# A change to a kernel

A Trainium2 kernel in raw Bass. Each change is traced through the code before it is run; then its result is given, and at the end why.

## The inputs

From the reference program:

~~~python
D_MODEL = 1024
BATCH = 1
SEQ = 1024
DEPTH = 2
DEC_BATCH = 8
DEC_SEQ = 8
PAST_LEN = 4096
PAGE_SIZE = 128
N_A = DEPTH // 2
N_B = DEPTH - N_A
CONV_W = 31
E_A = 2 * D_MODEL
HEAD_DIM = 64
N_HEADS = D_MODEL // HEAD_DIM
E_B = N_HEADS * HEAD_DIM
PLE_DIM = 256
Q_BLOCK = 128
F_BIAS_INIT = 3.0
EPS = 1e-6
kernel_name = 'yoco_conformer_fox_decode_step'
_drawn_inputs = setup_inputs
def setup_inputs(seed: int = 0) -> dict:
    key = jax.random.key(seed)
    ks = jax.random.split(key, 32)
    n_pages = PAST_LEN // PAGE_SIZE
    n_used = DEC_BATCH * n_pages
    n_pool = n_used + max(1, n_used // 4)
    f32 = jnp.float32
    def nrm(k, shape, scale):
        return jax.random.normal(k, shape, f32) * scale
    perm = jax.random.permutation(ks[0], n_pool)
    page_table = perm[:n_used].reshape(DEC_BATCH, n_pages).astype(jnp.int32)
    return {
        'x_prompt': nrm(ks[1], (BATCH, SEQ, D_MODEL), 1.0),
        'x_sample': nrm(ks[2], (DEC_BATCH, DEC_SEQ, D_MODEL), 1.0),
        'state_conv': nrm(ks[3], (N_A, DEC_BATCH, CONV_W - 1, E_A), 1.0),
        'cache_k': nrm(ks[4], (n_pool, PAGE_SIZE, N_HEADS, HEAD_DIM), 1.0),
        'cache_v': nrm(ks[5], (n_pool, PAGE_SIZE, N_HEADS, HEAD_DIM), 1.0),
        'cache_logf': jax.nn.log_sigmoid(F_BIAS_INIT + nrm(ks[6], (n_pool, PAGE_SIZE, N_HEADS), 1.0)),
        'page_table': page_table,
        'p_prompt': nrm(ks[7], (DEPTH, BATCH, SEQ, PLE_DIM), 1.0),
        'p_sample': nrm(ks[8], (DEPTH, DEC_BATCH, DEC_SEQ, PLE_DIM), 1.0),
        'a_norm': 1.0 + nrm(ks[9], (N_A, D_MODEL), 0.02),
        'a_w_in': nrm(ks[10], (N_A, D_MODEL, 3 * E_A), D_MODEL ** -0.5),
        'a_conv_w': nrm(ks[11], (N_A, CONV_W, E_A), CONV_W ** -0.5),
        'a_conv_b': nrm(ks[12], (N_A, E_A), 0.02),
        'a_ln_g': 1.0 + nrm(ks[13], (N_A, E_A), 0.02),
        'a_ln_b': nrm(ks[14], (N_A, E_A), 0.02),
        'a_w_out': nrm(ks[15], (N_A, E_A, D_MODEL), E_A ** -0.5),
        'kv_norm': 1.0 + nrm(ks[16], (D_MODEL,), 0.02),
        'kv_w': nrm(ks[17], (D_MODEL, 2 * E_B + N_HEADS), D_MODEL ** -0.5),
        'kv_k_norm': 1.0 + nrm(ks[18], (HEAD_DIM,), 0.02),
        'kv_f_bias': F_BIAS_INIT + nrm(ks[19], (N_HEADS,), 0.1),
        'b_norm': 1.0 + nrm(ks[20], (N_B, D_MODEL), 0.02),
        'b_w_q': nrm(ks[21], (N_B, D_MODEL, 2 * E_B), D_MODEL ** -0.5),
        'b_q_norm': 1.0 + nrm(ks[22], (N_B, HEAD_DIM), 0.02),
        'b_w_out': nrm(ks[23], (N_B, E_B, D_MODEL), E_B ** -0.5),
        'ple_w': nrm(ks[24], (DEPTH, PLE_DIM, D_MODEL), PLE_DIM ** -0.5),
        'ple_gate_w': nrm(ks[25], (DEPTH, D_MODEL, D_MODEL), D_MODEL ** -0.5),
    }
def setup_inputs(seed=0):
    import zlib
    import numpy as np
    out = dict(_drawn_inputs(seed))
    spreads = {}
    factors = {'cache_logf': 3.185,
     'a_conv_b': 4.768,
     'a_ln_g': 7.443,
     'a_ln_b': 8.0,
     'kv_norm': 2.84,
     'kv_k_norm': 2.833,
     'b_norm': 8.0,
     'b_q_norm': 8.0}
    for name, (base, spread) in spreads.items():
        noise = np.random.default_rng([zlib.crc32(name.encode()), seed]).standard_normal(out[name].shape)
        drawn = base * np.exp(spread * noise) if base else spread * noise
        out[name] = __import__('jax').numpy.asarray(drawn.astype(out[name].dtype))
    for name, factor in factors.items():
        out[name] = (out[name] * factor).astype(out[name].dtype)
    return out
~~~

## The kernel

This version passes the check below. Parts that the changes do not touch are left out, as marked.

~~~python
from contextlib import ExitStack
import concourse.bass as bass
from concourse import mybir
F32 = mybir.dt.float32
F32R = mybir.dt.float32r
BF16 = mybir.dt.bfloat16
I32 = mybir.dt.int32
ALU = mybir.AluOpType
ACT = mybir.ActivationFunctionType
AX_X = mybir.AxisListType.X
ds = bass.ds
P = 128
D = 1024
KD = D // P
SEQ = 1024
DB, DS = 8, 8
RS = DB * DS
# ... lines 18 to 23 left out
H, HD = 16, 64
PAIRS = H // 2
# ... lines 26 to 31 left out
NQ = SEQ // P
# ... lines 33 to 38 left out
U_CONV, U_OUT, U_PLE, U_K, U_V, U_F, U_Q, U_Z, U_TAIL = 0, 48, 64, 72, 80, 88, 89, 97, 105
# ... lines 40 to 42 left out
TILE = 4352
def atleast(eng, sem, value):
    if not isinstance(value, int) or value > 0:
        eng.wait_ge(sem, value)
def flat(ap):
    return ap.rearrange("p a n -> p (a n)")
def build(nc, xT, pT, wA, wO, wP, wB, wW, cw, est, cst, fcon, bcon, ck, cv, clf, ptab,
          yT, cpT, csT, kT, vR, lfT):
    zT = nc.dram_tensor("zT_scr", (NCH, P, R), F32, kind="Internal").ap()
    qT = nc.dram_tensor("qT_scr", (PAIRS, P, R), F32, kind="Internal").ap()
    gT = nc.dram_tensor("gT_scr", (PAIRS, P, R), F32, kind="Internal").ap()
    lfG = nc.dram_tensor("lfG_scr", (DB * H, PAST), F32, kind="Internal").ap()
# ... lines 55 to 60 stand in the diff
        class Map:
            def __init__(self, at):
                self.at = at
            def __call__(self, name, shape, dt=F32):
                n = 2 if dt == BF16 else 4
                for s in shape[1:]:
                    n *= s
                t = nc.alloc_sbuf_tensor_at(name, shape, dt, offset=self.at)
                self.at += (n + 31) // 32 * 32
                assert self.at <= sbuf_end, (name, self.at, sbuf_end)
                return t
        def sem(name):
            return ctx.enter_context(nc.semaphore(name))
        PS = ctx.enter_context(nc.psum_tensor("PS", [P, 8, 512], F32))
# ... lines 75 to 77 left out
        FCON = m("FCON", [P, 3, P])
        IDENT, ONES, BONES = FCON[:, 0, :], FCON[:, 1, :], FCON[:, 2, :]
# ... lines 80 to 89 left out
        HH = m("HH", [P, KD, R], F32R)
        HL = m("HL", [P, KD, R], F32R)
        at_c = m.at
        CC = m("CC", [P, NCH, R])
# ... lines 94 to 96 left out
        WL = [m(f"WL{s}", [P, SLOT], F32R) for s in range(2)]
# ... lines 98 to 118 left out
        PL = m("PL", [P, 2, R], F32R)
# ... lines 120 to 130 left out
        KN = m("KN", [P, R])
# ... lines 132 to 134 left out
        PB = [m(f"PB{s}", [P, 3, 512], BF16) for s in range(2)]
        assert m.at <= at_r
# ... lines 137 to 142 stand in the diff
        SMP = [m(f"SMP{s}", [P, 1]) for s in range(2)]
        RIP = [m(f"RIP{s}", [P, 1]) for s in range(2)]
# ... lines 145 to 147 left out
        QD = m("QD", [P, PAIRS, 32])
        OE = m("OE", [P, 2 * HD])
        assert m.at <= at_h
        m = Map(at_h)
        KV = [m(f"KV{s}", [P, GP, D]) for s in range(4)]
        PP = [m("PP0", [P, SEQ])]
        m = Map(at_c)
        SC = m("SC", [P, PAST + P])
        PT = [m(f"PT{s}", [P, SEQ]) for s in range(2)]
        PP.append(m("PP1", [P, SEQ]))
        OD = m("OD", [P, 4 * HD])
        assert m.at <= at_c + 7 * TILE
        m = Map(at_c + 7 * TILE)
        CB = m("CB", [96, PAST + RS], BF16)
# ... lines 162 to 183 stand in the diff
        WOF.append(Map(at_c)("WOF7", [P, D]))
        YS = Map(at_c + 7 * TILE)("YS", [RS, D])
        ZSM = Map(at_c + 8 * TILE)("ZSM", [P, PAIRS, RS])
        s_con, s_pt = sem("con_in"), sem("ptab_in")
        s_xin = [sem(f"xin{k}") for k in range(KD)]
        s_raw = [sem(f"raw_in{s}") for s in range(2)]
        s_hi, s_lo, s_unit = sem("whi"), sem("wlo"), sem("unit_done")
        s_sq0, s_st0, s_sd0, s_rc0 = sem("sq0"), sem("stat0"), sem("sd0"), sem("rstd0")
        s_t0, s_hh, s_h = sem("h_f32"), sem("h_hi"), sem("h_lo")
        s_est = [sem(f"est_in{s}") for s in range(2)]
        s_pad, s_u, s_zst, s_cst = (sem(x) for x in ("pad", "u", "z_out", "state_out"))
        s_prod, s_add, s_tap, s_c, s_csum = (sem(x) for x in ("prod", "add", "tap", "conv", "csum"))
        s_slot, s_eva = sem("slot_mm"), sem("slot_copied")
        s_mmu, s_mu, s_xc, s_sq1, s_var, s_sd1, s_rc1 = (
            sem(x) for x in ("mu_mm", "mu", "xc", "sq1", "var_mm", "sd1", "rstd1"))
        s_sqp = sem("sq1_pairs")
        s_t1, s_y1, s_m, s_mh, s_ml = (sem(x) for x in ("lnx", "lny", "m_f32", "m_hi", "m_lo"))
        s_z1 = [sem(f"z_in{s}") for s in range(2)]
        s_x1in, s_x1 = sem("x_in2"), sem("x1")
        s_xh, s_xl, s_prin, s_ph, s_pl = (sem(x) for x in ("x_hi", "x_lo", "p_in", "p_hi", "p_lo"))
        s_gate, s_sgp, s_t2, s_x2, s_sq2, s_ss2, s_st2, s_sd2, s_rc2 = (
            sem(x) for x in ("gate_mm", "gate_sig", "ple_prod", "x2", "sq2", "sumsq2", "stat2", "sd2", "rstd2"))
        s_g, s_gh, s_gl = sem("hkv_f32"), sem("hkv_hi"), sem("hkv_lo")
        s_kc, s_sq3, s_n, s_rs, s_rc, s_kn, s_kst = (
            sem(x) for x in ("kvq_copy", "sq3", "norm_mm", "norm_sd", "norm_rstd", "normed", "kq_out"))
        s_tr, s_vr, s_vst, s_zc = (sem(x) for x in ("v_transposed", "v_rows", "v_out", "z_silu"))
        s_gst = [sem(f"g_out{s}") for s in range(2)]
# ... lines 211 to 217 stand in the diff
        s_s, s_mx, s_nm, s_p, s_ri, s_pn, s_trp, s_ev, s_pv, s_o, s_ou, s_po = (
            sem(x) for x in ("scores", "row_max", "neg_max", "exp", "rinv", "probs", "p_transposed", "pt",
                             "pv", "o", "out_mm", "out_added"))
        s_dd, s_qn, s_sc, s_dmx, s_gmx, s_gm, s_ex, s_td, s_dv, s_rd, s_ridn, s_od, s_oe, s_oe2, s_to, s_os = (
            sem(x) for x in ("pages_used", "new_scores", "sc_copied", "group_max", "dec_max", "dec_neg_max", "dec_exp",
                             "d_transposed", "ptd", "dec_sum", "dec_rinv", "dec_o", "dec_o_heads", "dec_o_dup",
                             "dec_o_t", "dec_o_done"))
        s_zsm = sem("silu_z_in")
        s_wof, s_oz, s_ys, s_yc, s_yt, s_y = (
            sem(x) for x in ("wof_in", "oz", "ys_mm", "ys", "ys_t", "x3"))
        s_zero, s_braw, s_m4, s_end = sem("zero"), sem("braw_in"), sem("m4_in"), sem("y_out")
        block = ctx.enter_context(nc.Block())
        def paired(eng, n, body):
            for i in (0, 1):
                body(i, i, 0)
            with eng.Fori(1, n // 2 - 1) as i:
                body(2 * i, 0, i)
                body(2 * i + 1, 1, i)
            for i in (n - 2, n - 1):
                body(i, i % 2, i // 2)
        def at(t, i):
            return t[i] if isinstance(i, int) else t[ds(i, 1)].rearrange("x a b -> (x a) b")
# ... lines 240 to 255 left out
        SLOT_BANK = ((0, 1, 2), (3, 4, 0), (1, 2, 3))
# ... lines 257 to 261 left out
        order = (0, 7, 1, 6, 2, 5, 3, 4)
# ... lines 263 to 267 left out
        def started(b):
            return not (isinstance(b, int) and b == 0)
# ... lines 270 to 277 left out
        def _(sp):
            def raw(u, src, s, n=KD * P):
                atleast(sp, s_lo, u - 1)
                sp.dma_start(RAW[s][:, 0:n], src).then_inc(s_raw[s], 16)
# ... lines 282 to 332 left out
            def ple_loads(l, u0):
                with sp.Fori(0, KD // 2) as i:
                    for s in range(2):
                        raw(u0 + 2 * i + s, at(wP[l], 2 * i + s), (u0 + s) % 2, SLOT)
            ple_loads(0, U_PLE)
            for u in range(U_K, U_K + 2):
                raw(u, wB[u - U_K], u % 2)
# ... lines 340 to 349 stand in the diff
                    for kk in range(GP):
                        page = sp.value_load(PTAB[0:1, ds(NPG * b + GP * (t % NG) + kk, 1)], min_val=0,
# ... lines 352 to 354 left out
                        sp.dma_start(KV[t % 4][:, kk, :], at(ck if t < NG else cv, page)).then_inc(s_kv[t % 4], 16)
# ... lines 356 to 358 left out
            sp.wait_ge(s_ou, 16 * DB - 15)
# ... lines 360 to 364 left out
        def group(pe, st, s, xh, xl, nk, ready=None, first=True, last=True, off=0, base=0):
            for k in range(nk):
# ... lines 367 to 369 left out
                for r, (a, b) in enumerate(RCH):
# ... lines 371 to 373 left out
                    mm = pe.matmul(out, WL[s][:, kk], xh[:, k, a:b], start=False, stop=last and k == nk - 1)
            return mm
        def colsum(pe, st, src, first=True, last=True, w=None):
            for r, (a, b) in enumerate(RCH):
                mm = pe.matmul(bank(st, r)[:, 0:b - a], ONES if w is None else w, src[:, a:b], start=first, stop=last)
            return mm
        @block.tensor
        def _(pe):
# ... lines 382 to 385 left out
            def chunk(n, s, i):
                first = isinstance(n, int) and n == 0
                for kind in range(3):
                    w = (s + kind) % 2
                    pe.wait_ge(s_lo, 3 * n + kind + 1)
                    for r, (a, b) in enumerate(RCH):
# ... lines 392 to 396 left out
                        for k in range(KD):
# ... lines 398 to 402 left out
                            mm = pe.matmul(out, WL[w][:, kk], HH[:, k, a:b], start=False, stop=k == KD - 1)
# ... lines 404 to 493 left out
            def att_step(b, par, bh):
                real = not (isinstance(b, int) and b == DB)
                for t in range(16 if real else 1):
                    if real and t > NG:
                        decode_transpose(b, t - NG)
                    if real:
                        scores(b, t, par, bh)
                    if started(b) or t > 0:
                        prompt_transpose(b, t)
                    if t == 0 and started(b):
                        prompt_pv(b - 1, NQ - 1)
                    if real and t < NG:
                        decode_scores(b, t)
                    if t == 0 and started(b):
                        pe.wait_ge(s_oe2, b)
                        pe.wait_ge(s_ev, evacs(b, -1))
                        pe.transpose(PS[:, 6, 0:P], OE[:], IDENT).then_inc(s_to, 1)
                    if real and t > NG:
                        decode_pv(b, t)
                    if started(b) and real:
                        out_product(b, t, par, bh)
                    if real and t >= 2 and t % 2 == 0:
                        prompt_pv(b, t // 2 - 1)
                    if real and t == NG - 1:
                        new_scores(b)
                    if real and t == NG:
                        pe.wait_ge(s_ex, 9 * b + 1)
                        atleast(pe, s_os, b)
                        pe.wait_ge(s_ev, evacs(b, t - 1))
                        pe.transpose(PS[:, 6, 0:P], SC[:, PAST:PAST + P], IDENT).then_inc(s_td, 1)
                        decode_transpose(b, 0)
                        decode_pv(b, t)
# ... lines 526 to 533 stand in the diff
                    out = PS[:, 2 * hl + c, :]
                    pe.matmul(out[:, 0:e - a], BCON[0:96, B_SP + P * hl:B_SP + P * hl + P], CP[par][:, a:e],
                              start=True, stop=False)
# ... lines 537 to 544 stand in the diff
                pe.wait_ge(s_pn, 16 * b + t)
                nb = order[tp // 2] + 1
                for c in range((nb + 3) // 4):
# ... lines 548 to 557 left out
                    for k in range(4 * c, min(nb, 4 * c + 4)):
                        mm = pe.transpose(PS[:, 5 + c, P * (k % 4):P * (k % 4) + P],
                                          PP[tp % 2][:, P * k:P * k + P], IDENT)
                    mm.then_inc(s_trp, 1)
            def decode_scores(b, t):
# ... lines 563 to 570 left out
                for x in range(2):
                    for j in range(4):
                        p = 2 * j + x
                        mm = pe.matmul(PS[32 * j:32 * j + 32, 4, :], QD[:, p, :], KV[t % 4][:, :, P * p:P * p + P],
                                       start=False, stop=x == 1)
                mm.then_inc(s_dd, 1)
            def new_scores(b):
                pe.wait_ge(s_sc, 9 * b + NG)
                out = PS[:, 4, 0:RS]
                pe.matmul(out, BCON[0:96, B_SD:B_SD + P], CB[:, PAST:PAST + RS], start=True, stop=False)
                mn = slice(B_MN + RS * b, B_MN + RS * b + RS) if isinstance(b, int) else ds(B_MN + RS * b, RS)
                pe.matmul(out, BCON[:, B_ID:B_ID + P], BCON[:, mn], start=False, stop=False)
                for x in range(2):
                    for j in range(4):
                        p = 2 * j + x
                        mm = pe.matmul(PS[32 * j:32 * j + 32, 4, 0:RS], QD[:, p, :], KNW[:, p, :],
# ... lines 587 to 601 stand in the diff
                pe.wait_ge(s_dv, 9 * b + j + 1)
                pe.wait_ge(s_ev, evacs(b, NG + j - (2 if j else 1)))
                for kk in range(GP):
                    mm = pe.transpose(PS[:, 6, P * kk:P * kk + P], SC[:, 512 * j + P * kk:512 * j + P * kk + P], IDENT)
                mm.then_inc(s_td, 1)
            def decode_pv(b, t):
# ... lines 608 to 612 left out
                for kk in range(GP):
                    for g in range(4):
                        mm = pe.matmul(PS[32 * g:32 * g + 32, 4, 0:4 * HD], PTD[j % 2][:, kk, 32 * g:32 * g + 32],
# ... lines 616 to 621 left out
                mm.then_inc(s_dd, 1)
            def prompt_pv(b, i):
# ... lines 624 to 627 left out
                for k in range(order[i] + 1):
                    for hl in range(2):
                        mm = pe.matmul(PS[HD * hl:HD * hl + HD, 7, 0:P], VP[:, k, HD * hl:HD * hl + HD],
                                       PT[hl][:, P * k:P * k + P], start=k == 0, stop=k == order[i])
                mm.then_inc(s_pv, 1)
# ... lines 633 to 635 left out
            pe.wait_ge(s_zc, PAIRS)
            steps(pe, att_step)
# ... lines 638 to 650 stand in the diff
                pe.wait_ge(s_wof, 16 * PAIRS)
                for c in range(2):
                    mm = pe.matmul(PS[0:RS, c, :], OS[:, p, :], WOF[p][:, 512 * c:512 * c + 512], start=p == 0,
                                   stop=p == PAIRS - 1)
            mm.then_inc(s_ys, 1)
            pe.wait_ge(s_yc, 1)
            for k in range(KD):
                mm = pe.transpose(PS[:, 2, RS * k:RS * k + RS], YS[:, P * k:P * k + P], FCON[0:RS, 0, 0:RS])
            mm.then_inc(s_yt, 1)
# ... lines 660 to 662 left out
        def _(act):
            def hi(u, half_u, s, n=KD * P, conv=False):
# ... lines 665 to 685 left out
            def sigmoid_b(n, s, fills, r):
# ... lines 687 to 689 left out
                for dst, x, y, dec in u_place(UX[s], r):
                    src = PS[:, SLOT_BANK[0][r], x:y]
# ... lines 692 to 816 left out
            def h_hi(base):
                for k in range(KD):
                    act.wait_ge(s_g, base + k + 1)
                    act.activation(GH[:, k, :], (KN, SQ3)[k % 2][:], ACT.Copy).then_inc(s_gh, 1)
# ... lines 821 to 825 left out
            def norm(p, keys=True):
                act.wait_ge(s_n, p + 1)
                atleast(act, s_kn, p)
                scale, eps = (1.0 / HD, C_EPS) if keys else (1.0, C_EPQ)
# ... lines 830 to 832 left out
                g.then_inc(s_rs, 1)
            def square3(p, s, copies):
# ... lines 835 to 843 stand in the diff
                square3(m, s, m + 1)
            def v_unit(m, s, i):
# ... lines 846 to 851 stand in the diff
                if isinstance(m, int) and m == 0:
                    norm(PAIRS - 1)
            def q_unit(m, s, i):
                hi_next(U_Q, s, i)
                if isinstance(m, int) and m < 2:
# ... lines 857 to 862 stand in the diff
                square3(PAIRS + m, s, 2 * PAIRS + m + 1)
            def z_unit(m, s, i):
                if not (isinstance(m, int) and m == PAIRS - 1):
# ... lines 866 to 871 stand in the diff
                for r, (a, b) in enumerate(RCH):
                    g = act.activation(KC[s][:, a:b], bank(1 - s, r)[:, 0:b - a], ACT.Silu)
# ... lines 874 to 891 left out
            def att_step(b, par, bh):
                real = not (isinstance(b, int) and b == DB)
                for t in range(16 if real else 1):
                    item, hl = order[t // 2], t % 2
                    if real and t > NG:
                        decode_keys_first(b, t)
                    if t == NG:
                        act.wait_ge(s_qn, b + 1)
                        act.activation(SC[:, PAST:PAST + RS], PS[:, 4, 0:RS], ACT.Copy).then_inc(s_sc, 1)
                    if started(b) or t > 0:
                        tp = (t - 1) % 16
                        bb = b if t else b - 1
                        n = P * (order[tp // 2] + 1)
                        atleast(act, s_pv, NQ * bb + tp // 2)
                        for c in range((n + 511) // 512):
                            a, e = 512 * c, min(n, 512 * c + 512)
                            act.wait_ge(s_trp, evacs(bb, tp, c))
                            act.activation(PT[tp % 2][:, a:e], PS[:, 5 + c, 0:e - a], ACT.Copy).then_inc(s_ev, 1)
                    if not real:
                        continue
                    n = P * (item + 1)
                    act.wait_ge(s_nm, 16 * b + t + 1)
                    atleast(act, s_trp, evacs(b, t - 2) if started(b) or t > 1 else 0)
                    act.activation(PP[hl][:, 0:n], PS[:, 2 * hl:2 * hl + 2, :].rearrange("p a n -> p (a n)")[:, 0:n],
                                   ACT.Exp, bias=NMX[hl][:], accum_out=SMP[hl][:]).then_inc(s_p, 1)
                    if t < NG:
                        if isinstance(b, int) and b == t == 0:
                            for s in range(2):
                                act.wait_ge(s_gst[s], 16 * PAIRS // 2)
                        act.wait_ge(s_dd, 16 * b + t + 1)
                        atleast(act, s_td, 9 * b)
                        act.activation(SC[:, 512 * t:512 * t + 512], PS[:, 4, :], ACT.Copy).then_inc(s_sc, 1)
                        continue
                    j = t - NG
                    if j == 0:
                        act.wait_ge(s_gm, b + 1)
                        atleast(act, s_rd, b)
                        dec_exp(NG)
                        dec_exp(0)
                        act.wait_ge(s_td, 9 * b + 1)
                        atleast(act, s_dd, 16 * b)
                        act.activation(PTN[:], PS[0:RS, 6, 0:P], ACT.Copy).then_inc(s_dv, 1)
                    if j < NG - 1:
                        dec_exp(j + 1)
                    if j == 0:
                        decode_keys_first(b, t)
# ... lines 938 to 962 left out
        def _(pool):
            def lo(u, s, n=KD * P):
# ... lines 965 to 989 left out
            def csum(n):
                pool.wait_ge(s_c, n + 1)
                pool.wait_ge(s_csum, n + 1)
                src = tile(CC, n)
# ... lines 994 to 1025 left out
            def p_lo(l):
                for j in range(2):
                    pool.wait_ge(s_ph, 2 * l + j + 1)
                    pool.tensor_tensor(PL[:, j, :], PR[:, j, :], PH[:, j, :].bitcast(F32),
                                       ALU.subtract).then_inc(s_pl, 1)
            def ple(l, u0):
# ... lines 1032 to 1038 left out
                        add2(m - 1)
                paired(pool, KD, unit)
            lo(U_PLE, 0, SLOT)
# ... lines 1042 to 1050 stand in the diff
                pool.dma_start(vR[0:SEQ, cols].rearrange("(c p) n -> p c n", p=P), VR[:, 0:SEQ // P, :]).then_inc(s_vst, 16)
                pool.dma_start(vR[SEQ:R, cols], VR[0:RS, SEQ // P, :]).then_inc(s_vst, 16)
            def store_g(m, s):
                pool.wait_ge(s_zc, m + 1)
                pool.dma_start(at(gT, m), KC[s][:]).then_inc(s_gst[s], 16)
            def store_past(c, s):
# ... lines 1057 to 1068 stand in the diff
                    for hl in range(2):
                        dst = QD[HD * hl:HD * hl + HD, :, :].rearrange("p (j x) n -> p j x n", x=2)[
                            :, :, x, 16 * x + DS * hl:16 * x + DS * hl + DS]
                        src = qT.rearrange("(j x) p n -> p j x n", x=2)[HD * hl:HD * hl + HD, :, x, cols]
                        pool.dma_start(dst, src).then_inc(s_qd, 16)
                hs = slice(H * b, H * b + H) if isinstance(b, int) else ds(H * b, H)
                for x in range(3):
                    pool.dma_start(CB[32 * x:32 * x + H, 0:PAST], cPa[x, hs, :]).then_inc(s_cb, 16)
            def row(t, i, a, e):
                return t[i, :, a:e] if isinstance(i, int) else t[ds(i, 1), :, a:e].rearrange("x a b -> (x a) b")
            def load_vz(b):
                cols = slice(P * b, P * b + P) if isinstance(b, int) else ds(P * b, P)
                pool.dma_start(VP[:], vR[0:SEQ, cols].rearrange("(c p) n -> p c n", p=P)).then_inc(s_vp, 16)
                pool.dma_start(ZP[:], row(gT, b, 0, SEQ)).then_inc(s_zp, 16)
            def pads():
                for s in range(2):
                    pool.wait_ge(s_pst[s], 64)
                for s in range(2):
                    pool.memset(CP[s][:], 0.0).then_inc(s_pad2, 1)
# ... lines 1088 to 1094 left out
                pool.tensor_copy(BCON[:], BRAW[:]).then_inc(s_bcon, 1)
            def new_kv():
                pool.wait_ge(s_vst, 32 * PAIRS)
# ... lines 1098 to 1147 stand in the diff
            paired(pool, PAIRS, k_unit)
            paired(pool, PAIRS, v_unit)
            lo(U_Q, U_Q % 2)
            store_v(PAIRS - 1)
            store_past(PAIRS - 1, 1)
            paired(pool, PAIRS, q_unit)
            paired(pool, PAIRS, z_unit)
            store_g(PAIRS - 1, 1)
# ... lines 1156 to 1162 stand in the diff
                    load_vz(b)
# ... lines 1164 to 1177 stand in the diff
            pool.wait_ge(s_od, DB)
            for p in range(PAIRS):
                pool.dma_start(WOF[p][:], wW[p]).then_inc(s_wof, 16)
            p_lo(1)
            pool.wait_ge(s_ys, 1)
            lo(U_TAIL, U_TAIL % 2, SLOT)
            ple(1, U_TAIL)
        @block.vector
        def _(dve):
# ... lines 1187 to 1256 left out
            for k in range(KD):
                dve.wait_ge(s_xh, k + 1)
                dve.tensor_tensor(XL[:, k, :], X2[:, k, :], XH[:, k, :].bitcast(F32), ALU.subtract).then_inc(s_xl, 1)
# ... lines 1260 to 1263 left out
            def h_split(base, gain):
                for k in range(KD + 1):
# ... lines 1266 to 1270 left out
                    if k > 0:
                        dve.wait_ge(s_gh, base + k)
                        dve.tensor_tensor(GL[:, k - 1, :], (KN, SQ3)[(k - 1) % 2][:], GH[:, k - 1, :].bitcast(F32),
                                          ALU.subtract).then_inc(s_gl, 1)
            def norm(p, s, gain):
                dve.wait_ge(s_rs, p + 1)
# ... lines 1277 to 1282 stand in the diff
                dve.wait_ge(s_tr, m + 1)
                if isinstance(m, int) and m == 0:
                    dve.wait_ge(s_kn, PAIRS)
                else:
                    dve.wait_ge(s_vst, 32 * m)
                for c in range(2):
                    dve.tensor_copy(VR[:, 4 * c:4 * c + 4, :], PS[:, c, :].rearrange("p (c n) -> p c n", n=P))
                dve.tensor_copy(VR[0:RS, SEQ // P, :], PS[0:RS, 2, 0:P]).then_inc(s_vr, 1)
# ... lines 1291 to 1293 left out
            def past_sums():
# ... lines 1295 to 1297 left out
                dve.tensor_tensor_scan(CUM[:, 1:], LFP[:], LFP[:], CUM[:, 0:1], ALU.add, ALU.bypass).then_inc(s_cum, 1)
                dve.wait_ge(s_cum, 2)
# ... lines 1300 to 1305 stand in the diff
                    dve.wait_ge(s_vres, 1 + 4 * c + 2 * x)
                    dve.tensor_scalar(PB[s][:, x, :], v, 1.0, None, ALU.mult).then_inc(s_pb if x == 2 else s_vres, 1)
                    if x < 2:
                        dve.wait_ge(s_vres, 2 + 4 * c + 2 * x)
                        dve.tensor_tensor(v, v, PB[s][:, x, :], ALU.subtract).then_inc(s_vres, 1)
# ... lines 1311 to 1320 left out
            dve.wait_ge(s_unit, U_K - U_OUT)
# ... lines 1322 to 1327 left out
            dve.wait_ge(s_kst, 16 * PAIRS)
# ... lines 1329 to 1341 left out
            dve.tensor_tensor(E, E, S, ALU.mult).then_inc(s_f, 1)
            dve.wait_ge(s_f, 4)
            dve.tensor_tensor(S, E, E, ALU.mult).then_inc(s_f, 1)
            dve.wait_ge(s_f, 5)
            dve.wait_ge(s_kst, 32 * PAIRS)
            dve.tensor_scalar(A, S, 1.0 / 15, 0.0, ALU.mult, ALU.add).then_inc(s_f, 1)
            for j, odd in enumerate((13, 11, 9, 7, 5, 3)):
                dve.wait_ge(s_f, 6 + j)
                dve.scalar_tensor_tensor(out=A, in0=A, scalar=1.0 / odd, in1=S, op0=ALU.add,
                                         op1=ALU.mult).then_inc(s_f, 1)
            dve.wait_ge(s_f, 12)
# ... lines 1353 to 1371 left out
            def att_step(b, par, bh):
                real = not (isinstance(b, int) and b == DB)
                for t in range(16 if real else 1):
                    item, hl = order[t // 2], t % 2
# ... lines 1376 to 1399 left out
                    if t == NG and real:
                        dve.wait_ge(s_sc, 9 * b + NG + 1)
                        dve.tensor_reduce(MXD[:, NG:NG + 1], SC[:, PAST:PAST + RS], AX_X, ALU.max).then_inc(s_dmx, 1)
# ... lines 1403 to 1407 left out
                    if real:
                        dve.wait_ge(s_p, 16 * b + t + 1)
                        atleast(dve, s_pn, 16 * b + t - 1)
                        dve.reciprocal(RIP[hl][:], SMP[hl][:]).then_inc(s_ri, 1)
                        dve.wait_ge(s_ri, 16 * b + t + 1)
                        dve.tensor_scalar(PP[hl][:, 0:n], PP[hl][:, 0:n], RIP[hl][:], None, ALU.mult).then_inc(s_pn, 1)
                    if t == 0 and started(b):
                        prompt_o(b - 1, NQ - 1, 1 - par)
                        dve.wait_ge(s_to, b)
                        cols = slice(DS * b - DS, DS * b) if isinstance(b, int) else ds(DS * b - DS, DS)
                        for x in range(2):
                            src = PS[HD * x:HD * x + HD, 6, 0:P].rearrange("p (j x q) -> p j x q", x=2, q=DS)[:, :, x, :]
# ... lines 1420 to 1426 stand in the diff
                        dve.tensor_tensor(x, PS[:, 5, :], x, ALU.add).then_inc(s_po, 1)
                    if not real:
                        continue
                    if t >= 2 and hl == 0:
                        prompt_o(b, t // 2 - 1, par)
# ... lines 1432 to 1435 left out
            def prompt_o(b, i, par):
                dve.wait_ge(s_pv, NQ * b + i + 1)
                if i == 0:
                    dve.wait_ge(s_zp, 16 * (b + 1))
                    if not (isinstance(b, int) and b < 2):
                        dve.wait_ge(s_ou, 16 * b - 16)
                c = slice(P * order[i], P * order[i] + P)
                dve.tensor_tensor(OP[par][:, c], PS[:, 7, 0:P], ZP[:, c], ALU.mult).then_inc(s_o, 1)
# ... lines 1444 to 1505 left out
    for part in range(3):
        bcon[32 * part + hq // DS, B_SD + hq] = 1
        for hl in range(2):
# ... lines 1509 to 1547 left out
~~~

## The check

Each version is built for the chip and then run in the instruction-level simulator with its race detector on. The run must end, and the outputs must be finite and agree with the reference within bounds. A version can fail by a data race, a semaphore race, a deadlock, NaN or inf, wrong values, a read of memory that it has not written, or a refusal by the build. The simulator fills memory that was never written with NaN and refuses most reads of bytes that still belong to an earlier tile.

## Change 1, to the kernel above

~~~diff
--- before.py
+++ after.py
@@ -55,6 +55,8 @@
     cPr = nc.dram_tensor("cPr_scr", (3, H, SEQ), BF16, kind="Internal").ap()
     cPa = nc.dram_tensor("cPa_scr", (3, DB * H, PAST), BF16, kind="Internal").ap()
     cNw = nc.dram_tensor("cNw_scr", (3, H, RS), BF16, kind="Internal").ap()
+    kX = nc.dram_tensor("kX_scr", (PAIRS, 2, P, SEQ), F32, kind="Internal").ap()
+    qX = nc.dram_tensor("qX_scr", (PAIRS, 2, P, SEQ), F32, kind="Internal").ap()
     with ExitStack() as ctx:
         sbuf_base = (nc.sbuf_base + 31) // 32 * 32
         sbuf_end = nc.sbuf_usable_end
@@ -137,6 +139,8 @@
         VR = Map(at_c + 3 * TILE)("VR", [P, R // P + 1, P])
         VRES = LFP
         FPB = Map(at_c + 3 * TILE)("FPB", [H, 3, R], BF16)
+        KNH = [Map(m.at - 2 * 3072)("KNH0", [P, SEQ], F32R)]
+        KNL = [Map(at_c + 6 * TILE)("KNL0", [P, SEQ], F32R)]
         m = Map(at_x + KD * R * 4)
         NMX = [m(f"NMX{s}", [P, 1]) for s in range(2)]
         MXP = [m(f"MXP{s}", [P, 1]) for s in range(2)]
@@ -162,22 +166,23 @@
         CP = [m(f"CP{s}", [96, SEQ], BF16) for s in range(2)]
         BCON = m("BCON", [P, B_BF], BF16)
         M4 = m("M4", [P, B_N - B_M4])
-        KNW = m("KNW", [P, PAIRS, RS])
         VNW = m("VNW", [RS, D])
         BRAW = Map(m.at)("BRAW", [P, B_BF])
-        KT = [m("KT0", [P, SEQ])]
-        QT = [m("QT0", [P, SEQ])]
-        VP = m("VP", [P, NQ, P])
+        KX = [m("KX0", [P, 2, SEQ], F32R)]
+        KNH.append(Map(m.at)("KNH1", [P, SEQ], F32R))
         ZP = m("ZP", [P, SEQ])
+        KNL.append(Map(m.at)("KNL1", [P, SEQ], F32R))
+        QI = [m(f"QI{s}", [P, 3, P], F32R) for s in range(4)]
         PTN = m("PTN", [RS, P])
         assert m.at <= at_r
         m = Map(at_r)
-        KT.append(m("KT1", [P, SEQ]))
-        QT.append(m("QT1", [P, SEQ]))
+        KX.append(m("KX1", [P, 2, SEQ], F32R))
         OP = [m(f"OP{s}", [P, SEQ]) for s in range(2)]
-        WOP = [m(f"WOP{s}", [P, D]) for s in range(2)]
+        WOP = m("WOP", [P, D])
         PTD = [m(f"PTD{s}", [P, GP, P]) for s in range(2)]
         OS = m("OS", [P, PAIRS, RS])
+        VP = m("VP", [P, NQ, P])
+        KNW = m("KNW", [P, PAIRS, RS])
         m = Map(at_c + 9 * TILE)
         WOF = [m(f"WOF{p}", [P, D]) for p in range(PAIRS - 1)]
         assert m.at <= at_r
@@ -211,7 +216,9 @@
         s_fl, s_f, s_fe, s_fst = (sem(x) for x in ("fl", "logf_step", "logf_exp", "logf_out"))
         s_lfg, s_lfp, s_cum, s_pb, s_vres = (sem(x) for x in ("past_logf_gathered", "past_logf_in", "past_cum", "past_parts", "past_residual"))
         s_pst = [sem(f"past_out{s}") for s in range(2)]
-        s_q, s_wo = [sem(f"kq_in{s}") for s in range(2)], [sem(f"wo_in{s}") for s in range(2)]
+        s_q, s_wo = [sem(f"keys_in{s}") for s in range(2)], [sem(f"wo_in{s}") for s in range(2)]
+        s_qi = [sem(f"queries_in{s}") for s in range(4)]
+        s_knh, s_knl, s_kx = sem("normed_hi"), sem("normed_lo"), sem("parts_out")
         s_kv = [sem(f"pages_in{s}") for s in range(4)]
         s_pad2, s_bcon, s_knw, s_qd, s_cb, s_vp, s_zp = (
             sem(x) for x in ("pads", "bias_con", "new_kv_in", "qd_in", "cb_in", "v_in", "z_in"))
@@ -340,10 +347,31 @@
             sp.wait_ge(s_lfg, 16 * NPG * DB)
             sp.wait_ge(s_sd2, 1)
             sp.dma_start(LFP[:], lfG).then_inc(s_lfp, 16)
-            with sp.Fori(1, 16) as i:
-                for s in range(2):
-                    raw(U_K + 2 * i + s, at(wB, 2 * i + s), s)
-            raw(U_TAIL - 1, wB[U_TAIL - 1 - U_K], 0)
+            def store_normed(p, dst):
+                sp.wait_ge(s_kn, p + 1)
+                sp.dma_start(dst, KN[:]).then_inc(s_kst, 16)
+            def store_key_parts(p):
+                sp.wait_ge(s_knh, p + 1)
+                sp.dma_start(kX[p, 0, 0:HD], KNH[0][0:HD, :].bitcast(F32)).then_inc(s_kx, 16)
+                sp.dma_start(kX[p, 1, HD:P], KNH[0][HD:P, :].bitcast(F32)).then_inc(s_kx, 16)
+                sp.wait_ge(s_knl, p + 1)
+                sp.dma_start(kX[p, 0, HD:P], KNL[0][0:HD, :].bitcast(F32)).then_inc(s_kx, 16)
+                sp.dma_start(kX[p, 1, 0:HD], KNL[0][HD:P, :].bitcast(F32)).then_inc(s_kx, 16)
+            def store_query_parts(p):
+                sp.wait_ge(s_knh, PAIRS + p + 1)
+                sp.dma_start(qX[p, 0], KNH[1][:].bitcast(F32)).then_inc(s_kx, 16)
+                sp.wait_ge(s_knl, PAIRS + p + 1)
+                sp.dma_start(qX[p, 1], KNL[1][:].bitcast(F32)).then_inc(s_kx, 16)
+            for u in range(U_K + 2, U_TAIL):
+                raw(u, wB[u - U_K], u % 2)
+                if U_K + 5 <= u < U_K + 5 + PAIRS:
+                    store_normed(u - U_K - 5, kT[u - U_K - 5])
+                if U_Q + 5 <= u < U_Q + 5 + PAIRS:
+                    store_normed(PAIRS + u - U_Q - 5, qT[u - U_Q - 5])
+                if U_K + 5 <= u < U_K + 5 + PAIRS:
+                    store_key_parts(u - U_K - 5)
+                if U_Q + 5 <= u < U_Q + 5 + PAIRS:
+                    store_query_parts(u - U_Q - 5)
             sp.wait_ge(s_unit, U_TAIL - U_OUT)
             def pages(b):
                 for t in range(16):
@@ -526,8 +554,11 @@
             def scores(b, t, par, bh):
                 item, hl = order[t // 2], t % 2
                 n = P * (item + 1)
+                queries = QI[t // 2 % 4]
                 if t == 0:
-                    pe.wait_ge(s_q[par], 80 * (bh + 1))
+                    pe.wait_ge(s_q[par], 64 * (bh + 1))
+                if hl == 0:
+                    pe.wait_ge(s_qi[t // 2 % 4], 96 * b + 48 * (t // 8 + 1))
                 atleast(pe, s_p, 16 * b + t - 1)
                 for c in range((n + 511) // 512):
                     a, e = 512 * c, min(n, 512 * c + 512)
@@ -537,8 +568,9 @@
                     if e == n:
                         pe.matmul(out[:, n - P - a:n - a], BCON[:, B_ID:B_ID + P], BCON[:, B_MD:B_MD + P],
                                   start=False, stop=False)
-                    mm = pe.matmul(out[:, 0:e - a], QT[par][HD * hl:HD * hl + HD, P * item:P * item + P],
-                                   KT[par][HD * hl:HD * hl + HD, a:e], start=False, stop=True)
+                    pe.matmul(out[:, 0:e - a], queries[:, hl, :], KX[par][:, hl, a:e], start=False, stop=False)
+                    mm = pe.matmul(out[:, 0:e - a], queries[HD * hl:HD * hl + HD, 2, :],
+                                   KX[par][HD * hl:HD * hl + HD, hl, a:e], start=False, stop=True)
                 mm.then_inc(s_s, 1)
             def prompt_transpose(b, t):
                 tp = (t - 1) % 16
@@ -587,15 +619,16 @@
                                        start=False, stop=x == 1)
                 mm.then_inc(s_qn, 1)
             def out_product(b, t, par, bh):
-                half, mo = t // 8, t % 8
+                half, mo = t % 2, t // 2
                 pe.wait_ge(s_ev, evacs(b, t - 1, 0))
                 atleast(pe, s_po, 16 * b - 16 + t)
+                if t % 8 == 0:
+                    pe.wait_ge(s_wo[t // 8], 16 * b)
                 if t == 0:
-                    pe.wait_ge(s_wo[1 - par], 16 * (bh + par))
                     pe.wait_ge(s_o, NQ * b - 1)
-                if t == 8:
+                if t == 1:
                     pe.wait_ge(s_o, NQ * b)
-                pe.matmul(PS[:, 5, :], WOP[1 - par][:, P * mo:P * mo + P],
+                pe.matmul(PS[:, 5, :], WOP[:, P * mo:P * mo + P],
                           OP[1 - par][:, 512 * half:512 * half + 512], start=True, stop=True).then_inc(s_ou, 1)
             def decode_transpose(b, j):
                 pe.wait_ge(s_ex, 9 * b + j + 2)
@@ -638,13 +671,16 @@
             for u in range(2 * KD):
                 if u == 0:
                     pe.wait_ge(s_o, NQ * DB)
-                    pe.wait_ge(s_wo[1], 16 * DB // 2)
+                    pe.wait_ge(s_wo[0], 16 * DB)
+                if u == KD:
+                    pe.wait_ge(s_wo[1], 16 * DB)
+                if u == 0:
                     pe.wait_ge(s_od, DB)
                     pe.wait_ge(s_os, DB)
                     pe.wait_ge(s_po, 16 * (DB - 1))
                 if u >= 4:
                     pe.wait_ge(s_po, 16 * (DB - 1) + u - 3)
-                pe.matmul(PS[:, 3 + u % 4, :], WOP[1][:, P * (u // 2):P * (u // 2) + P],
+                pe.matmul(PS[:, 3 + u % 4, :], WOP[:, P * (u // 2):P * (u // 2) + P],
                           OP[1][:, 512 * (u % 2):512 * (u % 2) + 512], start=True, stop=True).then_inc(s_ou, 1)
             pe.wait_ge(s_oz, 1)
             for p in range(PAIRS):
@@ -835,9 +871,19 @@
                 atleast(act, s_n, p)
                 act.wait_ge(s_kc, copies)
                 act.activation(SQ3[:], KC[s][:], ACT.Square).then_inc(s_sq3, 1)
+            def parts_hi(p, phase):
+                act.wait_ge(s_kn, p + 1)
+                if phase == 0:
+                    atleast(act, s_kx, 64 * p)
+                else:
+                    act.wait_ge(s_kx, 64 * PAIRS + 32 * (p - PAIRS))
+                atleast(act, s_knl, p)
+                act.activation(KNH[phase][:], KN[:, 0:SEQ], ACT.Copy).then_inc(s_knh, 1)
             def k_unit(m, s, i):
                 hi_next(U_K, s, i)
                 atleast(act, s_kn, m - 1)
+                if not (isinstance(m, int) and m < 2):
+                    parts_hi(m - 2, 0)
                 copy_out(U_K + m, s)
                 if not (isinstance(m, int) and m == 0):
                     norm(m - 1)
@@ -846,6 +892,7 @@
                 hi_next(U_V, s, i)
                 if isinstance(m, int) and m < 2:
                     act.wait_ge(s_kn, PAIRS - 1 + m)
+                    parts_hi(PAIRS - 2 + m, 0)
                 else:
                     act.wait_ge(s_tr, m - 1)
                 copy_out(U_V + m, s)
@@ -857,6 +904,7 @@
                     act.wait_ge(s_tr, PAIRS - 1 + m)
                 else:
                     act.wait_ge(s_kn, PAIRS + m - 1)
+                    parts_hi(PAIRS + m - 2, 1)
                 copy_out(U_Q + m, s)
                 if not (isinstance(m, int) and m == 0):
                     norm(PAIRS + m - 1, keys=False)
@@ -866,6 +914,7 @@
                     hi_next(U_Z, s, i)
                 if isinstance(m, int) and m < 2:
                     act.wait_ge(s_kn, 2 * PAIRS - 1 + m)
+                    parts_hi(2 * PAIRS - 2 + m, 1)
                 else:
                     act.wait_ge(s_gst[s], 16 * i)
                 act.wait_ge(s_unit, U_Z + m + 1 - U_OUT)
@@ -1042,9 +1091,6 @@
             p_lo(0)
             ple(0, U_PLE)
             add2(KD - 1)
-            def store_kn(p, dst):
-                pool.wait_ge(s_kn, p + 1)
-                pool.dma_start(dst, KN[:]).then_inc(s_kst, 16)
             def store_v(m):
                 cols = slice(m * P, m * P + P) if isinstance(m, int) else ds(m * P, P)
                 pool.wait_ge(s_vr, m + 1)
@@ -1057,12 +1103,23 @@
                 cols = slice(c * 512, c * 512 + 512) if isinstance(c, int) else ds(c * 512, 512)
                 pool.wait_ge(s_pb, c + 1)
                 pool.dma_start(cPa[:, :, cols].rearrange("x h n -> h x n"), PB[s][:]).then_inc(s_pst[s], 16)
-            def load_kq(b, par):
-                pool.dma_start(KT[par][:], row(kT, b, 0, SEQ)).then_inc(s_q[par], 16)
-                pool.dma_start(QT[par][:], row(qT, b, 0, SEQ)).then_inc(s_q[par], 16)
+            def load_keys(b, par):
+                src = kX[b] if isinstance(b, int) else kX[ds(b, 1)].rearrange("x h p n -> (x h) p n")
+                pool.dma_start(KX[par][:].bitcast(F32), src.rearrange("h p n -> p h n")).then_inc(s_q[par], 16)
+                load_bias(b, par)
+            def load_bias(b, par):
                 hs = slice(2 * b, 2 * b + 2) if isinstance(b, int) else ds(2 * b, 2)
                 for x in range(3):
                     pool.dma_start(CP[par][32 * x:32 * x + 2, :], cPr[x, hs, :]).then_inc(s_q[par], 16)
+            def load_queries(b, i):
+                cols = slice(P * order[i], P * order[i] + P)
+                hi, lo = [qX[b, x, :, cols] if isinstance(b, int) else
+                          qX[ds(b, 1), x, :, cols].rearrange("x p n -> (x p) n") for x in range(2)]
+                dst = QI[i % 4]
+                for half in range(2):
+                    pool.dma_start(dst[HD * half:HD * half + HD, 0:2, :].bitcast(F32),
+                                   hi.rearrange("(h d) n -> d h n", d=HD)).then_inc(s_qi[i % 4], 16)
+                pool.dma_start(dst[:, 2, :].bitcast(F32), lo).then_inc(s_qi[i % 4], 16)
             def load_qc(b):
                 cols = slice(SEQ + DS * b, SEQ + DS * b + DS) if isinstance(b, int) else ds(SEQ + DS * b, DS)
                 for x in range(2):
@@ -1098,50 +1155,57 @@
                 pool.dma_start(KNW[:], kT[:, :, SEQ:R].rearrange("a p n -> p a n")).then_inc(s_knw, 16)
                 pool.dma_start(VNW[:], vR[SEQ:R, :]).then_inc(s_knw, 16)
             def queries():
+                forget_out()
+                pool.wait_ge(s_fst, 48)
                 pool.wait_ge(s_kst, 32 * PAIRS)
                 pool.wait_ge(s_bcon, 1)
                 pool.wait_ge(s_pad2, 4)
-                pool.dma_start(KT[0][:], kT[0, :, 0:SEQ]).then_inc(s_q[0], 16)
-                pool.dma_start(QT[0][:], qT[0, :, 0:SEQ]).then_inc(s_q[0], 16)
+                pool.wait_ge(s_kx, 96 * PAIRS)
                 load_qc(0)
+                load_keys(0, 0)
+                for x in range(4):
+                    load_queries(0, x)
             def forget_out():
                 pool.wait_ge(s_f, F_STEPS)
                 pool.dma_start(lfT, FL[0:H, :]).then_inc(s_fst, 16)
                 pool.dma_start(cPr.rearrange("x h n -> h x n"), FPB[:, :, 0:SEQ]).then_inc(s_fst, 16)
                 pool.dma_start(cNw.rearrange("x h n -> h x n"), FPB[:, :, SEQ:R]).then_inc(s_fst, 16)
             def biases():
-                pool.wait_ge(s_fst, 48)
-                for x in range(3):
-                    pool.dma_start(CP[0][32 * x:32 * x + 2, :], cPr[x, 0:2, :]).then_inc(s_q[0], 16)
                 for x in range(3):
                     pool.dma_start(CB[32 * x:32 * x + H, PAST:PAST + RS], cNw[x]).then_inc(s_cb, 16)
-                pool.wait_ge(s_gst[0], 64)
-                load_vz(0)
             q_work = {0: pads, 1: pads_cb, 6: constants, 7: new_kv}
-            z_work = {1: queries, 6: forget_out, 7: biases}
+            z_work = {6: queries, 7: biases}
+            def parts_lo(p, phase):
+                pool.wait_ge(s_knh, p + 1)
+                if phase == 0:
+                    atleast(pool, s_kx, 64 * p)
+                else:
+                    pool.wait_ge(s_kx, 64 * PAIRS + 32 * (p - PAIRS))
+                pool.tensor_tensor(KNL[phase][:], KN[:, 0:SEQ], KNH[phase][:].bitcast(F32),
+                                   ALU.subtract).then_inc(s_knl, 1)
             def k_unit(m, s, i):
                 lo_next(U_K, s, i)
-                if not (isinstance(m, int) and m == 0):
-                    store_kn(m - 1, at(kT, m - 1))
+                if not (isinstance(m, int) and m < 2):
+                    parts_lo(m - 2, 0)
             def v_unit(m, s, i):
                 lo_next(U_V, s, i)
-                if isinstance(m, int) and m == 0:
-                    store_kn(PAIRS - 1, kT[PAIRS - 1])
-                else:
+                if isinstance(m, int) and m < 2:
+                    parts_lo(PAIRS - 2 + m, 0)
+                if not (isinstance(m, int) and m == 0):
                     store_v(m - 1)
                     store_past(m - 1, 1 - s)
             def q_unit(m, s, i):
                 lo_next(U_Q, s, i)
-                if not (isinstance(m, int) and m == 0):
-                    store_kn(PAIRS + m - 1, at(qT, m - 1))
+                if not (isinstance(m, int) and m < 2):
+                    parts_lo(PAIRS + m - 2, 1)
                 if isinstance(m, int) and m in q_work:
                     q_work[m]()
             def z_unit(m, s, i):
                 if not (isinstance(m, int) and m == PAIRS - 1):
                     lo_next(U_Z, s, i)
-                if isinstance(m, int) and m == 0:
-                    store_kn(2 * PAIRS - 1, qT[PAIRS - 1])
-                else:
+                if isinstance(m, int) and m < 2:
+                    parts_lo(2 * PAIRS - 2 + m, 1)
+                if not (isinstance(m, int) and m == 0):
                     store_g(m - 1, 1 - s)
                 if isinstance(m, int) and m in z_work:
                     z_work[m]()
@@ -1156,7 +1220,12 @@
             pool.wait_ge(s_unit, U_TAIL - U_OUT)
             for s in range(2):
                 pool.wait_ge(s_gst[s], 16 * PAIRS // 2)
+            load_vz(0)
             pool.memset(SC[:, PAST + RS:], 0.0).then_inc(s_pad2, 1)
+            def load_wo(b, part):
+                half = slice(4 * P * part, 4 * P * part + 4 * P)
+                src = wW[b, :, half] if isinstance(b, int) else wW[ds(b, 1), :, half].rearrange("x a n -> (x a) n")
+                pool.dma_start(WOP[:, half], src).then_inc(s_wo[part], 16)
             def att_step(b, par, bh):
                 if started(b):
                     pool.wait_ge(s_o, NQ * b)
@@ -1164,14 +1233,26 @@
                 last = isinstance(b, int) and b == DB - 1
                 if not last:
                     atleast(pool, s_s, 16 * b)
-                    load_kq(b + 1, 1 - par)
-                if started(b) and not (isinstance(b, int) and b == 1):
-                    pool.wait_ge(s_ou, 16 * b - 16)
-                pool.dma_start(WOP[par][:], at(wW, b)).then_inc(s_wo[par], 16)
+                    load_keys(b + 1, 1 - par)
+                if started(b):
+                    atleast(pool, s_ou, 16 * b - 16)
+                    load_wo(b - 1, 1)
+                for x in range(4, 8):
+                    pool.wait_ge(s_s, 16 * b + 2 * x - 6)
+                    load_queries(b, x)
+                if started(b):
+                    pool.wait_ge(s_ou, 16 * b - 8)
+                load_wo(b, 0)
                 if not last:
                     pool.wait_ge(s_qn, b + 1)
                     load_qc(b + 1)
-            paired(pool, DB, att_step)
+                    for x in range(4):
+                        pool.wait_ge(s_s, 16 * b + 2 * x + 10)
+                        load_queries(b + 1, x)
+            for b in range(DB):
+                att_step(b, b % 2, b // 2)
+            pool.wait_ge(s_ou, 16 * DB - 16)
+            load_wo(DB - 1, 1)
             pool.wait_ge(s_qn, DB)
             pool.dma_start(ZSM[:], gT[:, :, SEQ:R].rearrange("a p n -> p a n")).then_inc(s_zsm, 16)
             pool.wait_ge(s_o, NQ * DB)
@@ -1277,6 +1358,7 @@
                 dve.reciprocal(RS3[:], RS3[:]).then_inc(s_rc, 1)
                 dve.wait_ge(s_rc, p + 1)
                 atleast(dve, s_kst, 16 * p)
+                atleast(dve, s_knl, p)
                 dve.scalar_tensor_tensor(out=KN[:], in0=KC[s][:], scalar=CST[:, gain:gain + 1], in1=RS3[:],
                                          op0=ALU.mult, op1=ALU.mult).then_inc(s_kn, 1)
             def rows_first(m):
@@ -1300,6 +1382,8 @@
                 dve.tensor_scalar(VRES[:], CUM[:, 1:], CUM[:, PAST:], -1.0, ALU.subtract, ALU.mult).then_inc(s_vres, 1)
             def past_parts(c, s, i):
                 v = VRES[:, c * 512:(c + 1) * 512] if isinstance(c, int) else VRES[:, ds(c * 512, 512)]
+                if isinstance(c, int) and c == 0:
+                    dve.wait_ge(s_kx, 64 * PAIRS)
                 if not (isinstance(c, int) and c < 2):
                     dve.wait_ge(s_pst[s], 16 * i)
                 for x in range(3):
@@ -1420,7 +1504,7 @@
                             o = dve.tensor_copy(OS[HD * x:HD * x + HD, :, cols], src)
                         o.then_inc(s_os, 1)
                     if started(b) and real:
-                        half, mo = t // 8, t % 8
+                        half, mo = t % 2, t // 2
                         dve.wait_ge(s_ou, 16 * b - 16 + t + 1)
                         atleast(dve, s_po, 16 * b - 32 + t + 1 if not (isinstance(b, int) and b == 1) else 0)
                         x = X2[:, mo, 512 * half:512 * half + 512]
~~~

### Trace

1. Hunks in order:
 - DRAM scratch: kX and qX, (8,2,128,1024) F32.
 - SBUF: KNH0 starts 6144 bytes before the end of the map that ends with PB. KNL0 at `at_c + 6*TILE`. KX0, ZP/KNH1, QI/KNL1 below at_r. KX1, a single WOP, VP and KNW above at_r.
 - Semaphores: s_qi[4], s_knh, s_knl, s_kx.
 - SP: raw loads unrolled, with KN stores and part stores between them.
 - PE: scores take two matmuls per chunk. out_product order becomes `half, mo = t % 2, t // 2`. The tail uses WOP.
 - ACT: parts_hi. Pool: parts_lo, load_keys, load_queries, queries at z 6, load_wo, att_step unrolled.
 - DVE: s_knl wait in norm, s_kx wait in past_parts, new half/mo.

2. Space. Old below at_r: KNW 2048 + KT0, QT0, VP, ZP at 4096 each = 18432. New: KX0 8192 + ZP 4096 + four QI at 3·128·4 = 1536 (6144) = 18432. These are equal, so `assert m.at <= at_r` is unchanged. Above at_r: old 4096+4096+8192+8192+4096+2048 = 30720; new 8192+8192+4096+4096+2048+4096+2048 = 32768. That is 2048 more, and the total behind it is left out.

3. Arithmetic of the scores. kX[p,0] holds high of head 0 in rows 0..63 and its low in rows 64..127. kX[p,1] holds low of head 1 in rows 0..63 and its high in 64..127. QI[:,hl,:] holds high query of head hl on both halves, since each half DMA writes `hi.rearrange("(h d) n -> d h n")`. The first matmul gives qh·(kh+kl). The second takes ql rows HD*hl.. with KX rows HD*hl.., which are kh for both heads. Only ql·kl is dropped. SBUF partitions stay in dim 0. The values hold.

4. Does the key phase deadlock? For norm(p), DVE waits s_kst 16p and s_knl p. p=3: store_normed(2) stands at u=79, after raw(79), which needs s_lo 78, that is lo(77). Pool does lo(77) first in k_unit(4), then parts_lo(2). ACT k_unit(4) does hi(77), waits s_kn 3, then parts_hi(2), then norm(3). Nothing circles.

5. The last key pair: past_parts(0) waits s_kx 512. Pair 7 is stored at u=84, after raw(84) needs lo(82). Pool's v_unit(1) runs lo(82) and parts_lo(7) before store_past(0), which needs s_pb. ACT v_unit(1) waits s_kn 8; rows_first(0) shows DVE has made norm(7) by the first v unit. No cycle is found in the printed lines.

6. Can s_kx fill early from later DMAs? Pair p stores only after s_knh p+1, and parts_hi(p) waited 64·p. Query pair p likewise waits 512+32·p. At each wait the count equals everything issued, so it is unambiguous. Final: 512+256 = 768 = 96·8, which queries() waits for.

7. Reuse of KNH1 and KNL1: KX0, which covers BRAW, is loaded after s_bcon. QI is loaded after s_kx 768. ZP is loaded by load_vz(0) after that on Pool. Closed by `pool.wait_ge(s_kx, 96 * PAIRS)`. Whether KNH1 or KNL1 meets buffers live in the query phase depends on left-out offsets.

8. Attention semaphores. s_q: load_keys gives 16+48 = 64 per use, matching 64(bh+1). s_qi: 48 per load, two per b. Item x=4 loads after s_s 16b+2, when t=0,1 are done; next-step x=0 loads after 16b+10, when t=8,9 are done. The PE wait 96b+48(t//8+1) matches, and each refill follows a PE wait for the previous load.

9. WOP. Part 0 is read at t=0..7, part 1 at t=8..15. load_wo(b,0) waits s_ou 16b-8, the end of t=7 in step b. load_wo(b-1,1) waits 16b-16. PE waits 16b on each. Tail: u=0 needs 128 on s_wo[0]; u=8 needs 128 on s_wo[1], loaded after s_ou 112. All agree.

10. out_product inputs: half 0 reads blocks 0..3, items i=0,2,4,6, ready at s_o 8b-1. Half 1 at t=1 needs item 7, waited as 8b. DVE makes it in t=0 before its s_ou wait. No cycle. The X2 add uses the same tile per t, guarded by the old s_po count.

11. KN readers. KN used to be read only by the store; now ACT `KN[:, 0:SEQ]` and Pool parts_lo read it too. norm gained `atleast(dve, s_knl, p)`, so rewrites by norm are covered. Does anything else write KN afterwards? The forget-gate chain has `dve.wait_ge(s_kst, 32 * PAIRS)` directly before `dve.tensor_scalar(A, S, ...)`. That wait guards a store's source, and s_kst counts only stores out of KN, so A evidently reuses KN's bytes. The line naming A is left out.

12. Does s_kst 256 now imply the last part reads? store_normed(15) stands at u=101: raw(101) needs s_lo 100, lo(99), the first act of Pool z_unit(1). The store then needs only s_kn 16. ACT's parts_hi(15) comes after hi(99) in its z_unit(1); Pool's parts_lo(15) comes after lo(99). store_query_parts(7), the one that waits s_knh and s_knl 16, follows the store on SP. So 256 can arrive while both reads of KN are pending. No printed DVE line waits s_knl 16 or s_kx 768 before A.

13. Could another path order them? ACT's exponential for this gate (s_fe) stands in left-out lines. If it came late in the z units it might order ACT's read, and Pool's through s_gst. Nothing printed shows it.

14. Weighing: counts, ring reuse, the score algebra and WOP halves close. What remains is DVE's write of A against the reads of KN by parts_hi(15) and parts_lo(15), guarded in the printed lines only by the KN store. This rests on A lying in KN, which the old wait strongly suggests. The forecast is a data race, with a real chance of a pass if A lies elsewhere or hidden waits order it.

Verdict before the run: it fails with a data race (chance of passing: 44 in 100).

### Result

The version failed with a data race.

~~~text
RaceCondition: Single-core race (core 0)
WRITE(KN_102) without proper synchronization with prior op READ(KN_102) which is Pool instruction #368, but this WRITE is only synchronized with Pool instructions through #367.
Prior Instruction I-15538 :  PL TensorTensor wait:S[parts_out]>=736 out=[dt.float32r@KNL1_147_set:[[1024, 128], [1, 1024]]] in=[dt.float32@KN_102_set:[[1088, 128], [1, 1024]], dt.float32@KNH1_145_set:[[1024, 128], [1, 1024]]] op=AluOpType.subtract  update:S[normed_lo]++1
Current Instruction I-17464 : DVE TensorScalarPtr wait:S[kq_out]>=256 out=[dt.float32@KN_102_set:[[1088, 16], [1, 1088]]] in=[dt.float32@RS3_101_set:[[1088, 16], [1, 1088]], 0.06666666666666667, 0] op0=AluOpType.mult reverse0=False op1=AluOpType.add reverse1=False apply_transpose=False is_tensor_scalar_addr=False is_scalar_tensor_tensor=False is_tensor_tensor_scan=False negate_second_output=False  update:S[logf_step]++1
~~~

## Trying a fix

Steps 11 and 12 found it. DVE's `A`, which the message shows is KN_102, waits only for kq_out 256; Pool's prior read is `parts_lo(15)`, after parts_out 736. A repair must order A behind normed_lo 16; `s_knh` before each subtract covers ACT's read too.

~~~diff
--- before.py
+++ after.py
@@ -1429,4 +1429,5 @@
             dve.wait_ge(s_f, 5)
             dve.wait_ge(s_kst, 32 * PAIRS)
+            dve.wait_ge(s_knl, 2 * PAIRS)
             dve.tensor_scalar(A, S, 1.0 / 15, 0.0, ALU.mult, ALU.add).then_inc(s_f, 1)
             for j, odd in enumerate((13, 11, 9, 7, 5, 3)):
~~~

`s_knl` reaches exactly 16, and its last step follows both reads of KN, so the write is ordered. The new wait adds no cycle in the printed lines: `parts_hi(15)` and `parts_lo(15)` need norms and stores that do not depend on A, and `forget_out` comes later, at z 6. No space changes. The risk is a second fault in the attention steps or the moved buffers, which the first run never reached; it leaves a pass likely. Chance of passing: 72 in 100.

The patched version passed the check.

The pass confirms that the added wait orders the write, and no further fault showed; the patched version was not run on a chip. It cures the fault: that write, and the DVE's work behind it, now come after the last subtract; no other printed place needs mending. The forecast's "moved buffers, which the first run never reached" is too wide: Pool had already issued `new_kv`'s load into the moved KNW.

## Why change 1 failed

The rule: a wait on a buffer's store orders a later writer behind that store's read and what is ordered before it; a reader that is not ordered before the store needs some other order. Before the change the store was the only printed reader of the normed queries, so its count protected the write.

A chip would be exposed to harm (not run): the Trainium skill's architecture page says that engines run in parallel, synchronise only through semaphores, and that unsynced access to the same memory is a real hazard. Partitions 0 to 15 of the last query pair's low part could be taken from gate values.

The trace in hindsight. The forecast before the first run was right, and by the right cause. Steps 11 and 12 decided it. Placing A in KN was an inference from the wait; its definition is left out, and the message settles it.

Step 6 is false in "At each wait the count equals everything issued". When `parts_lo(p)` waits for 64p, the stores from KNH0 may already be issued, up to 64p + 32; in the query phase 16 more may be. The wait still holds because `parts_hi(p)` met the same threshold before raising `s_knh`.

Step 11's "KN used to be read only by the store" is too wide: the printed `h_hi` on ACT and `h_split` on the DVE also read `(KN, SQ3)[k % 2]`, for the `GH` and `GL` split. It holds for the normed keys and queries, which is what the argument needs. Step 7's "which covers BRAW" rests on a size that is not printed. Step 13's doubt is settled for Pool's read; for ACT's read the message says nothing, and the patched version orders both.

To carry over. When a change gives a buffer new readers on other engines, look at every later writer of those bytes, aliases under another name included, and check that each is ordered after the new readers, by its own wait or through another chain, and not only after the old store.
